# A change to a kernel

A Trainium2 kernel in Tile. Each change is traced through the code before it is run; then its result is given, and at the end why.

## The inputs

From the reference program:

~~~python
D_MODEL = 1024
BATCH = 1
SEQ = 1024
DEPTH = 1
N_META = 16
D_CONV = D_MODEL
CONV_WIDTH = 31
HG_HEADS = 8
HG_DK = 128
HG_DV = D_MODEL // HG_HEADS
D_HK = HG_HEADS * HG_DK
D_HV = HG_HEADS * HG_DV
CHUNK = 64
EPS = 1e-6
SPLIT_SIZES = (D_CONV, D_CONV, D_CONV, D_HK, D_HK, D_HV, D_HV, D_MODEL, D_MODEL)
D_IN = D_CONV * 3 + D_HK * 2 + D_HV * 2 + D_MODEL * 2
_first_inputs = first_inputs
_narrow_inputs = first_inputs
LEFT_CHUNKS = 8
BAND = (LEFT_CHUNKS + 1) * CHUNK
ATT_HEAD_DIM = 64
ATT_HEADS = D_MODEL // 128
ATT_WIDTH = ATT_HEADS * ATT_HEAD_DIM
REL_CLIP = 128
CONV_CH = D_MODEL // 4
CONV_K = 3
SG_WIDTH = D_MODEL // 4
SG_GROUPS = 4
SG_GROUP_DIM = SG_WIDTH // SG_GROUPS
SG_BLOCK = 128
GROUP_DIM = 64
MIX_WIDTH = ATT_WIDTH + CONV_CH + SG_WIDTH
N_GROUPS = MIX_WIDTH // GROUP_DIM
IN_WIDTH = 3 * ATT_WIDTH + 3 * CONV_CH + 2 * SG_WIDTH
D_FF = 4 * D_MODEL
_first_inputs_2 = second_inputs
_narrow_inputs_2 = second_inputs
D_MIX = D_MODEL
OFF_Q = 0
def setup_inputs(seed=0):
    out = dict(first_inputs(seed))
    for name, value in second_inputs(seed + 1).items():
        if name != "x":
            out[name + "_2"] = value
    for name, value in third_inputs(seed + 2).items():
        if name != "x":
            out[name + "_3"] = value
    return out
def setup_inputs(seed=0):
    import zlib
    import numpy as np
    out = dict(_drawn_inputs(seed))
    spreads = {}
    factors = {'rel_bias_2': 2.765}
    for name, (base, spread) in spreads.items():
        noise = np.random.default_rng([zlib.crc32(name.encode()), seed]).standard_normal(out[name].shape)
        drawn = base * np.exp(spread * noise) if base else spread * noise
        out[name] = __import__('jax').numpy.asarray(drawn.astype(out[name].dtype))
    for name, factor in factors.items():
        out[name] = (out[name] * factor).astype(out[name].dtype)
    return out
~~~

## The kernel

This version passes the check below. Parts that the changes do not touch are left out, as marked.

~~~python
from contextlib import ExitStack
import numpy as np
import concourse.bass as bass
from concourse import mybir
F32 = mybir.dt.float32
F32R = mybir.dt.float32r
I32 = mybir.dt.int32
AF = mybir.ActivationFunctionType
ALU = mybir.AluOpType
AX = mybir.AxisListType
PSUM = bass.MemoryType.PSUM
DRAM = bass.MemoryType.DRAM
T = 1024
NM = 16
TM = T + NM
KT = 8
OPS = ("P1", "P2", "P5", "P6", "P7", "P4", "P3")
HALF = 512
XA = NM + HALF
SLOT = 4 * (14 + TM)
WN = 8 * 264
WSPLIT = 4
ALPHA = 2.0 ** 0.25
T2 = ((0, HALF), (HALF, HALF))
NEG = -1e30
VEC_SIZES = (
# ... lines 27 to 31 left out
VECS = {}
NV = 0
# ... lines 34 to 36 left out
class Body:
    def __init__(self, ctx, tc, ins, out):
# ... lines 39 to 41 left out
        self.const = e(tc.tile_pool(name="const", bufs=1))
        self.wp = e(tc.tile_pool(name="wp", bufs=2))
        self.hs = e(tc.tile_pool(name="hs", bufs=8))
        self.dr = e(tc.tile_pool(name="dr", bufs=1, space=DRAM))
        self.psd = e(tc.tile_pool(name="psd", bufs=4, space=PSUM))
        self.pss = e(tc.tile_pool(name="pss", bufs=4, space=PSUM))
        self.wk = e(tc.tile_pool(name="wk", bufs=2))
        nc = self.nc
        c = self.const
        self.vecs = c.tile([128, NV], F32, name="vecs")
        nc.sync.dma_start(out=self.vecs, in_=self.i["vecs"])
        self.ones = c.tile([128, 128], F32, name="ones")
        nc.vector.memset(self.ones, 1.0)
        self.eps6 = c.tile([128, 1], F32, name="eps6")
        nc.vector.memset(self.eps6, 1e-6)
        self.eps5 = c.tile([128, 1], F32, name="eps5")
        nc.vector.memset(self.eps5, 1e-5)
        self.one1 = c.tile([128, 1], F32, name="one1")
        nc.vector.memset(self.one1, 1.0)
    def phase(self, name, bufs=2):
        self.end_phase()
        self.ph = ExitStack()
        self.pw = self.ph.enter_context(self.tc.tile_pool(name="pw" + name, bufs=bufs))
        return self.pw
    def end_phase(self):
        if getattr(self, "ph", None) is not None:
            self.ph.close()
        self.ph = None
    def hp(self):
        return self.tc.high_priority(3000)
    def vec(self, name, j=None, n=1):
        o, k = VECS[name]
        if j is None:
            return self.vecs[:, o:o + k]
        return self.vecs[:, o + j:o + j + n]
    def slot(self, shape, dt=F32, name="slot"):
        return self.hs.tile(shape, dt, tag="slot", name=name)
    def halves(self, name, dt=F32):
        return [self.slot([128, KT, HALF], dt, name=f"{name}{j}") for j in range(2)]
    def weights(self, aps):
        self.wq = list(aps)
        self.wready = []
        self.wnext()
    def wnext(self):
        if not self.wq:
            return
        ap = self.wq.pop(0)
        nc = self.nc
        n = ap.shape[-1]
        with self.tc.high_priority(400):
            raw = self.wp.tile([128, WN], F32, tag="wraw", name="wraw", bufs=1)[:, :n]
            nc.sync.dma_start(out=raw, in_=ap)
            hi = self.wp.tile([128, WN], F32R, tag="whi", name="whi")[:, :n]
            lo = self.wp.tile([128, WN], F32R, tag="wlo", name="wlo")[:, :n]
            for o in range(0, n, n // WSPLIT):
                c = slice(o, o + n // WSPLIT)
                self.split(raw[:, c], hi[:, c], lo[:, c])
        self.wready.append((hi, lo))
    def wget(self, ahead=True):
        if not self.wready:
            self.wnext()
        r = self.wready.pop(0)
        if ahead:
            self.wnext()
        return r
    def split(self, src, hi, lo):
        self.nc.scalar.copy(out=hi, in_=src)
        self.nc.vector.tensor_tensor(out=lo, in0=src, in1=hi.bitcast(F32), op=ALU.subtract)
    def mm3(self, ps, w, x, first, last):
        mm = self.nc.tensor.matmul
        mm(ps, w[0], x[0], start=first, stop=False)
        mm(ps, w[0], x[1], start=False, stop=False)
        mm(ps, w[1], x[0], start=False, stop=last)
    def psum_d(self):
        return self.psd.tile([128, 512], F32, tag="d", name="psd")
    def psum_s(self):
        return self.pss.tile([128, 512], F32, tag="s", name="pss")
    def dense(self, w, f, x, t0=0, n=HALF, kt=KT, ks=None):
        ps = self.psum_d()[:, :n]
        v = [a.rearrange("p (f k c) -> p f k c", k=kt, c=128) for a in w]
        ks = list(ks or range(kt))
        for k in ks:
            y = x(k) if callable(x) else [a[:, k] for a in x]
            self.mm3(ps, [a[:, f, k] for a in v], [a[:, t0:t0 + n] for a in y], k == ks[0], k == ks[-1])
        return ps
    def dense_tok(self, w, x, t0, n=128):
        nf = w[0].shape[-1] // 8
        ps = self.psum_d()[:n, :nf]
        if nf == 256:
            v = [a.rearrange("p (f k c) -> p k f c", k=KT, c=128) for a in w]
        else:
            v = [a.rearrange("p (k c) -> p k c", k=KT) for a in w]
        for k in range(KT):
            self.mm3(ps, [a[:, k, t0:t0 + n] for a in x], [a[:, k] for a in v], k == 0, k == KT - 1)
        return ps
    def colsum(self, src, lhsT=None):
        ps = self.psum_s()[:, :src.shape[-1]]
        self.nc.tensor.matmul(ps, self.ones if lhsT is None else lhsT, src, start=True, stop=True)
        return ps
    def rstd(self, dst, src, scale, eps):
        self.nc.scalar.activation(out=dst, in_=src, func=AF.Sqrt, scale=scale, bias=eps[:dst.shape[0]])
        self.nc.vector.reciprocal(out=dst, in_=dst)
        return dst
    def t(self, tag="t", n=512, dt=F32):
        return self.wk.tile([128, XA], dt, tag=tag, name=tag, bufs=1 if tag == "acc" else 2)[:, :n]
    def p(self, tag, n=TM, **kw):
        return self.pw.tile([128, n], F32, tag=tag, name=tag, **kw)
    def squares(self, c, scale=None):
        V, S = self.nc.vector, self.nc.scalar
        acc = None
        for k in range(KT):
            sq = self.t("acc" if k == 0 else "t")
            kw = {} if scale is None else {"scale": scale[:, k:k + 1]}
            S.activation(out=sq, in_=c(k) if callable(c) else c[:, k], func=AF.Square, **kw)
            if k:
                V.tensor_tensor(out=acc, in0=acc, in1=sq, op=ALU.add)
            else:
                acc = sq
        return acc
    def columns(self, acc):
        n = acc.shape[-1] // 128
        ps = self.psum_s()[:, 0:n]
        for i in range(n):
            self.nc.tensor.matmul(ps[:, i:i + 1], acc[:, 128 * i:128 * i + 128], self.ones[:, 0:1], start=True, stop=True)
        return ps
    def row(self, col):
        n = col.shape[-1]
        ps = self.psum_s()[:, :128 * n]
        for i in range(n):
            self.nc.tensor.matmul(ps[:, 128 * i:128 * i + 128], col[:, i:i + 1].to_broadcast([128, 128]), self.ident,
                                  start=True, stop=True)
        return ps
    def head_wide(self, col):
        wide = self.t("r")
        self.nc.scalar.copy(out=wide.rearrange("p (m c) -> p m c", c=64), in_=col.unsqueeze(2).to_broadcast([128, 8, 64]))
        return wide
    def head_rows(self, wide):
        ps = self.psum_s()
        for m in range(4):
            c = slice(128 * m, 128 * m + 128)
            self.nc.tensor.matmul(ps[:, c], wide[:, c], self.ident, start=True, stop=True)
        return ps
    def col(self):
        return self.wk.tile([128, 4], F32, tag="col", name="col", bufs=8)
    def split_scaled(self, src, scale, hi, lo):
        self.nc.scalar.activation(out=hi, in_=src, func=AF.Copy, scale=scale)
        self.nc.vector.scalar_tensor_tensor(out=lo, in0=src, scalar=scale, in1=hi.bitcast(F32), op0=ALU.mult, op1=ALU.subtract)
    def layernorm_T(self, c, eps, tag="t"):
        V, S = self.nc.vector, self.nc.scalar
        acc = self.t("acc")
        V.tensor_tensor(out=acc, in0=c(0), in1=c(1), op=ALU.add)
        for k in range(2, KT):
            V.tensor_tensor(out=acc, in0=acc, in1=c(k), op=ALU.add)
        mu = self.col()
        S.activation(out=mu, in_=self.columns(acc), func=AF.Copy, scale=1.0 / 1024)
        mu = self.row(mu)
        acc = self.t("acc")
        for k in range(KT):
            V.tensor_tensor(out=c(k), in0=c(k), in1=mu, op=ALU.subtract)
            sq = acc if k == 0 else self.t(tag)
            S.activation(out=sq, in_=c(k), func=AF.Square)
            if k:
                V.tensor_tensor(out=acc, in0=acc, in1=sq, op=ALU.add)
        r = self.row(self.rstd(self.col(), self.columns(acc), 1.0 / 1024, eps))
        for k in range(KT):
            V.tensor_tensor(out=c(k), in0=c(k), in1=r, op=ALU.mult)
    def split_halves(self, src, name, shape=None):
        Y = []
        for hf in range(2):
            y = [self.slot([128, KT, HALF], F32R, name=f"{name}{hf}{j}") for j in range(2)]
            for k in range(KT):
                self.split(src(hf, k), y[0][:, k], y[1][:, k])
            Y.append(y)
        return Y
    def order(self):
        i = self.i
        W = i["w_in"]
# ... lines 219 to 228 left out
        W = i["w_in_2"]
# ... lines 230 to 236 left out
    def run(self):
        nc = self.nc
        self.weights(self.order())
        self.ident = self.const.tile([128, 128], F32, name="ident")
        nc.sync.dma_start(out=self.ident, in_=self.i["ident"])
        H = self.block1()
        self.block3(*self.block2(H))
        self.end_phase()
    def out_proj(self, Y, w_name, ks, res, alpha, post, start=None, each=None):
        V = self.nc.vector
        H, kept = [], {}
        for hf in range(2):
# ... lines 249 to 251 left out
            for p in (2, 3, 1, 0) if hf else range(4):
                w = kept[p] if p in kept else self.wget(hf == 1 or p < 3)
                if hf == 0 and p > 1:
                    kept[p] = w
                for j in range(2):
                    kt = 2 * p + j
                    xr = self.t("xr")
                    with self.hp():
                        self.nc.gpsimd.dma_start(out=xr, in_=res(hf, kt))
                    ps = self.dense(w, j, Y[hf], ks=ks)
                    with self.hp():
                        if alpha is None:
                            V.tensor_tensor(out=h[:, kt], in0=ps, in1=xr, op=ALU.add)
                        else:
                            V.scalar_tensor_tensor(out=h[:, kt], in0=xr, scalar=alpha, in1=ps, op0=ALU.mult, op1=ALU.add)
                    if each is not None:
                        each(hf, kt, h[:, kt])
                if hf == 1 and p == 2:
                    self.wnext()
            if post is not None:
                post(hf, h)
            H.append(h)
        return H
    def mlp_up(self, B, H, up, late=None):
        nc = self.nc
        V, S, PE = nc.vector, nc.scalar, nc.tensor
        self.phase("m", 4)
        hd = self.dr.tile([128, 4, 7, 4, HALF], F32, name="hd")
        def activate(dst, src=None):
            S.activation(out=dst, in_=dst if src is None else src, func=AF.Relu)
            S.activation(out=dst, in_=dst, func=AF.Square)
            return dst
        def store(p, name, src):
            nc.gpsimd.dma_start(out=hd[:, p // 4, OPS.index(name), p % 4], in_=src)
        def sums(p, b11, b12, b21, b22):
            t2, t3, t4 = (self.p("v", HALF) for _ in range(3))
            V.tensor_tensor(out=t3, in0=b22, in1=b12, op=ALU.subtract)
            V.tensor_tensor(out=b12, in0=b12, in1=b11, op=ALU.subtract)
            V.tensor_tensor(out=t2, in0=b22, in1=b12, op=ALU.subtract)
            V.tensor_tensor(out=t4, in0=b21, in1=t2, op=ALU.subtract)
            for name, x in (("P7", t3), ("P5", b12), ("P6", t2), ("P4", t4)):
                store(p, name, x)
        ws = [self.wget(), self.wget(False)]
        hid = {}
        for hf in range(2):
            if hf:
                (b11, b21), (b12, b22) = ([h[:, 4 * kh:4 * kh + 4] for kh in range(2)] for h in H)
                TT = [self.slot([128, 2, 4, HALF], F32R, name=f"T{j}") for j in range(1, 3)]
# ... lines 300 to 315 left out
            for p in range(2):
                for j in range(2):
                    ps = self.dense(ws[p], j, lambda k: [B[hf][k // 4][:, x, k % 4] for x in range(2)])
                    with self.hp():
                        h = hid[j, hf, p] = activate(self.t((("t", "r"), ("xr", "acc"))[hf][j]), ps)
                        if (j, hf) != (0, 1):
                            store(p, {(0, 0): "P1", (1, 0): "P2", (1, 1): "P3"}[j, hf], h)
                if hf:
                    sums(p, *(hid[j, x, p] for j in range(2) for x in range(2)))
        T1, T2, T3, T4 = TT
        (B11, B21), (B12, B22) = B
        moving = {"P1": B11, "P2": B21, "P3": B22, "P4": T4, "P5": T1, "P6": T2, "P7": T3}
        NS = 14
        seq = [(n, name) for n in range(NS) for name in OPS]
        st = [{} for _ in range(NS)]
        ring = []
        def load(n):
            if n < NS:
                raw = self.wp.tile([128, WN], F32, tag="wraw", name="wraw", bufs=1)[:, :2048]
                nc.sync.dma_start(out=raw, in_=self.i[up][2 + n])
                st[n]["A"] = {(f + 1, k + 1): raw[:, 1024 * f + 512 * k:1024 * f + 512 * k + 512] for f in range(2) for k in range(2)}
        def prepare(i):
            n, name = seq[i]
            z = st[n]
            if i % 2 == 0:
                tag = ("whi", "wlo")[i // 2 % 2]
                ring.append(self.wp.tile([128, WN], F32R, tag=tag, name=tag)[:, :2048].rearrange("p (o x c) -> p o x c", o=2, x=2))
            op = z[name] = ring[-1][:, i % 2]
            A = z["A"]
            def combine(key, x, y, o, dst=None):
                z[key] = self.p("s", HALF) if dst is None else dst
                V.tensor_tensor(out=z[key], in0=x, in1=y, op=o)
            if name == "P5":
                combine("S", A[2, 1], A[2, 2], ALU.add)
            elif name == "P6":
                combine("S", z["S"], A[1, 1], ALU.subtract, z["S"])
            elif name == "P7":
                combine("S3", A[1, 1], A[2, 1], ALU.subtract)
            elif name == "P3":
                combine("S4", A[1, 2], z["S"], ALU.subtract)
            src = {"P1": A[1, 1], "P2": A[1, 2], "P3": z.get("S4"), "P4": A[2, 2], "P5": z.get("S"), "P6": z.get("S"),
                   "P7": z.get("S3")}[name]
            self.split(src, op[:, 0], op[:, 1])
            if name == "P3":
                load(n + 1)
        def product(i):
            n, name = seq[i]
            z = st[n]
            ps = z["ps"] = self.psum_s() if i % 2 else self.psum_d()
            w, x = z[name], moving[name]
            for k in range(4):
                c = slice(128 * k, 128 * k + 128)
                self.mm3(ps, [w[:, y, c] for y in range(2)], [x[:, y, k] for y in range(2)], k == 0, k == 3)
            def add(dst, src, ps=ps):
                V.tensor_tensor(out=dst, in0=ps, in1=src, op=ALU.add)
                return dst
            with self.hp():
                if name == "P1":
                    z["P1s"] = self.t("r")
                    S.copy(out=z["P1s"], in_=ps)
                elif name == "P2":
                    z["B11"] = activate(add(self.t("t"), z["P1s"]))
                    store(n + 2, "P1", z["B11"])
                elif name == "P5":
                    z["P5s"] = ps
                elif name == "P6":
                    z["U2"] = add(self.t("xr"), z["P1s"])
                elif name == "P7":
                    z["U3"] = add(self.t("acc"), z["U2"])
                    add(z["U2"], z["U2"], z["P5s"])
                    z["B22"] = activate(add(self.t("r"), z["U3"], z["P5s"]))
                    store(n + 2, "P3", z["B22"])
                elif name == "P4":
                    z["B21"] = activate(add(z["U3"], z["U3"]))
                    store(n + 2, "P2", z["B21"])
                elif name == "P3":
                    z["B12"] = activate(add(z["U2"], z["U2"]))
            if name == "P3":
                sums(n + 2, z["B11"], z["B12"], z["B21"], z["B22"])
        AHEAD = 6
        load(0)
        for i in range(-AHEAD, len(seq)):
            if i + AHEAD < len(seq):
                with self.tc.high_priority(200):
                    prepare(i + AHEAD)
            if i >= 0:
                product(i)
        return hd
    def mlp_down(self, hd, res, alpha, down, done, tokens=False, step=None):
        nc = self.nc
        V, S = nc.vector, nc.scalar
        sums = [self.slot([128, 2, 4, HALF], name=f"sum{j}") for j in range(2)]
        u2, c11, c22, u3 = (x[:, j] for x in sums for j in range(2))
        saved = [self.slot([128, 2, 4 * HALF], name=f"S{j}") for j in range(2)]
        seq = [(name, c) for name in OPS for c in range(4)]
        blocks = {"P1": (0,), "P2": (1,), "P5": (2, 3), "P6": (0,), "P7": (0, 2), "P4": (3,), "P3": (1,)}
        A, ops, banks = {}, {}, {}
        def fetch(i):
            name, c = seq[i]
            A[i] = self.slot([128, 2, 4 * HALF], name="A")
            for j, x in enumerate(blocks[name]):
                nc.sync.dma_start(out=A[i][:, j], in_=down[c, x])
        def prepare(i):
            name, c = seq[i]
            raw = [self.p("v" if i % 2 else "s", HALF) for _ in range(4)]
            for k in range(4):
                nc.gpsimd.dma_start(out=raw[k], in_=hd[:, c, OPS.index(name), k])
            x = self.slot([128, 2, 4, HALF], F32R, name="Bx")
            w = [self.wp.tile([128, WN], F32R, tag=tag, name=tag)[:, :4 * HALF] for tag in ("whi", "wlo")]
            t = A.pop(i)
            s = saved[c // 2][:, c % 2]
            dst, a, b, o = {"P5": (s, t[:, 0], t[:, 1], ALU.add), "P6": (s, s, t[:, 0], ALU.subtract),
                            "P7": (t[:, 0], t[:, 0], t[:, 1], ALU.subtract), "P3": (t[:, 0], t[:, 0], s, ALU.subtract),
                            }.get(name, (t[:, 0], None, None, None))
            for k in range(4):
                u = slice(HALF * k, HALF * k + HALF)
                if a is not None:
                    V.tensor_tensor(out=dst[:, u], in0=a[:, u], in1=b[:, u], op=o)
                self.split(dst[:, u], w[0][:, u], w[1][:, u])
                self.split(raw[k], x[:, 0, k], x[:, 1, k])
            ops[i] = w, x
        def add(dst, x, y):
            V.tensor_tensor(out=dst, in0=x, in1=y, op=ALU.add)
        def residual(dst, src, hf, fh, m):
            i, j = (hf, fh) if tokens else (fh, hf)
            xr = self.t("xr")
            nc.gpsimd.dma_start(out=xr, in_=res[:, 4 * i + m, HALF * j:HALF * j + HALF])
            V.scalar_tensor_tensor(out=dst, in0=xr, scalar=alpha, in1=src, op0=ALU.mult, op1=ALU.add)
        def evacuate(name, m, ps):
            if name == "P1":
                S.copy(out=u2[:, m], in_=ps)
                residual(c11[:, m], ps, 0, 0, m)
            elif name == "P2":
                add(c11[:, m], ps, c11[:, m])
                done(0, 0, m, c11[:, m])
            elif name == "P5":
                S.copy(out=c22[:, m], in_=ps)
            elif name == "P6":
                add(u2[:, m], ps, u2[:, m])
            elif name == "P7":
                add(u3[:, m], ps, u2[:, m])
                add(u2[:, m], u2[:, m], c22[:, m])
                add(c22[:, m], c22[:, m], u3[:, m])
                residual(u3[:, m], u3[:, m], 0, 1, m)
                residual(c22[:, m], c22[:, m], 1, 1, m)
                residual(u2[:, m], u2[:, m], 1, 0, m)
                done(1, 1, m, c22[:, m])
            elif name == "P4":
                add(u3[:, m], ps, u3[:, m])
                done(0, 1, m, u3[:, m])
            elif name == "P3":
                add(u2[:, m], ps, u2[:, m])
                done(1, 0, m, u2[:, m])
        def product(i):
            name, c = seq[i]
            w, x = ops.pop(i)
            if c == 0:
                banks[name] = [(self.psum_s if OPS.index(name) % 2 else self.psum_d)() for _ in range(4)]
            if step is not None:
                step(name, c)
            for m in range(4):
                ps = banks[name][m]
                for k in range(4):
                    if tokens:
                        a = [x[:, y, k, 128 * m:128 * m + 128] for y in range(2)]
                        b = [y[:, HALF * k:HALF * k + HALF] for y in w]
                    else:
                        a = [y[:, HALF * k + 128 * m:HALF * k + 128 * m + 128] for y in w]
                        b = [x[:, y, k] for y in range(2)]
                    self.mm3(ps, a, b, c == 0 and k == 0, c == 3 and k == 3)
                if c == 3:
                    with self.hp():
                        evacuate(name, m, ps)
        fetch(0)
        fetch(1)
        for i in range(-1, len(seq)):
            if i + 1 < len(seq):
                with self.tc.high_priority(100):
                    prepare(i + 1)
                    if i + 3 < len(seq):
                        fetch(i + 3)
            if i >= 0:
                product(i)
        self.wnext()
        return [[c11, u3], [u2, c22]]
    def block1(self):
        nc, tc = self.nc, self.tc
        V, S = nc.vector, nc.scalar
        wk = self.phase("1", 4)
        HV = ((0, XA), (XA, HALF))
        X = []
        for hf, (t0, n) in enumerate(HV):
            xf = self.slot([128, KT, n], name="xf")
            for k in range(0, KT, 2):
                nc.sync.dma_start(out=xf[:, k:k + 2], in_=self.i["xT"][:, k:k + 2, t0:t0 + n])
            r = self.t("r", n)
            halves = [slice(u0, u0 + n // 2) for u0 in range(0, n, n // 2)]
            ps = [self.psum_s()[:, :n // 2] for u in halves]
            for k in range(KT):
                sq = self.p("A")[:, :n]
                S.activation(out=sq, in_=xf[:, k], func=AF.Square)
                for u, q in zip(halves, ps):
                    nc.tensor.matmul(q, self.ones, sq[:, u], start=k == 0, stop=k == KT - 1)
            for u, q in zip(halves, ps):
                self.rstd(r[:, u], q, 1.0 / 1024, self.eps6)
            x = [self.slot([128, KT, n], F32R, name=f"X{hf}{j}") for j in range(2)]
            for k in range(KT):
                V.scalar_tensor_tensor(out=xf[:, k], in0=xf[:, k], scalar=self.vec("norm_g", k), in1=r,
                                       op0=ALU.mult, op1=ALU.mult)
                self.split(xf[:, k], x[0][:, k], x[1][:, k])
            X.append(x)
        ALL = ((0, 0, 0, 264), (264, 0, 264, 264), (XA, 1, 0, HALF))
        NOM = ((0, 0, NM, HALF), (HALF, 1, 0, HALF))
        lb = self.const.tile([128, 4, 8], F32, name="lb")
        V.tensor_tensor(out=lb[:, 0], in0=self.vec("lb0"), in1=self.vec("lb1"), op=ALU.max)
        for j in range(2):
            V.tensor_tensor(out=lb[:, 1 + j], in0=self.vec(f"lb{j}"), in1=lb[:, 0], op=ALU.subtract)
            S.activation(out=lb[:, 1 + j], in_=lb[:, 1 + j], func=AF.Exp)
        V.tensor_tensor(out=lb[:, 2], in0=lb[:, 1], in1=lb[:, 2], op=ALU.add)
        V.reciprocal(out=lb[:, 2], in_=lb[:, 2])
        V.tensor_tensor(out=lb[:, 0], in0=lb[:, 1], in1=lb[:, 2], op=ALU.mult)
        V.tensor_scalar(out=lb[:, 3], in0=lb[:, 0], scalar1=-1.0, scalar2=1.0, op0=ALU.mult, op1=ALU.add)
        od = self.dr.tile([128, KT, T], F32, name="od")
        gates = [self.dr.tile([128, KT, T], F32, name=nm) for nm in ("mconv", "mrec")]
        CA = [self.slot([128, 4, 14 + TM], name=f"CA{j}") for j in range(2)]
        for j in range(2):
            nc.gpsimd.memset(CA[j][:, :, 0:14], 0.0)
        C = lambda hf, k: CA[k // 4][:, k % 4, HALF * hf:HALF * hf + HALF]
        sa = self.slot([128, 2304 + 1152 + 448 + 128], name="hgA")
# ... lines 545 to 554 left out
        for hp in range(4):
# ... lines 556 to 560 left out
            for j in range(2):
# ... lines 562 to 566 left out
                V.tensor_scalar(out=k, in0=f, scalar1=-1.0, scalar2=1.0, op0=ALU.mult, op1=ALU.add)
                ks.append(k)
            wq = self.wget()
            for j in range(2):
# ... lines 571 to 573 left out
            for m in range(9):
                hf, t0, n = (0, 0, NM) if m == 8 else (0, NM + 128 * m, 128) if m < 4 else (1, 128 * (m - 4), 128)
                S.copy(out=v[:n, m], in_=self.dense_tok(wi, X[hf], t0, n))
            for j in range(2):
                self.hgrn_head(2 * hp + j, fs[j], ks[j], qs[j], v[:, :, 128 * j:128 * j + 128], attn, masks, kT, st, ob, od)
            wb, wa = self.wget(), self.wget()
            for j in range(2):
# ... lines 581 to 590 left out
                with tc.high_priority(-100000):
                    for t0, n in T2:
                        c = self.t("acc")
                        S.activation(out=c, in_=a[:, t0:t0 + n], func=AF.Identity, scale=self.vec("conv_w", 31 * kt),
                                     bias=self.vec("conv_b", kt))
# ... lines 596 to 608 left out
        O = self.halves("O")
# ... lines 610 to 621 left out
        for hf in range(2):
            self.layernorm_T(lambda k: C(hf, k), self.eps6, "xr")
            for k in range(KT):
                S.activation(out=C(hf, k), in_=C(hf, k), func=AF.Silu, scale=self.vec("ln_g", k), bias=self.vec("ln_b", k))
        zd = self.dr.tile([128, KT, T], F32, name="zd")
# ... lines 627 to 635 left out
        def convolved():
            for hf in range(2):
                for k in range(KT):
                    g = self.t("r")
                    nc.gpsimd.dma_start(out=g, in_=zd[:, k, HALF * hf:HALF * hf + HALF])
                    c = C(hf, k)
                    V.tensor_tensor(out=c, in0=c, in1=g, op=ALU.mult)
        M = None
        for src, gate in ((lambda hf, k: O[hf][:, k], gates[1]), (C, gates[0])):
            Y = self.split_halves(src, "Y")
            first = M is None
            if first:
                M = self.halves("M")
                convolved()
            for p in range(4):
                w = self.wget()
                for j in range(2):
                    kt = 2 * p + j
                    for hf, (t0, n) in enumerate(T2):
                        g = self.t("xr")
                        with self.hp():
                            nc.gpsimd.dma_start(out=g, in_=gate[:, kt, t0:t0 + n])
# ... lines 658 to 663 left out
        Y = self.split_halves(lambda hf, k: M[hf][:, k], "Ym")
        self.end_phase()
        gg = self.const.tile([128, 8], F32, name="gg")
        V.tensor_tensor(out=gg, in0=self.vec("final_g"), in1=self.vec("mix_g"), op=ALU.mult)
        self.x2 = self.dr.tile([128, KT, T], F32, name="x2")
        self.N = []
        H = self.out_proj(Y, "w_out", range(KT), lambda hf, kt: self.i["xT"][:, kt, NM + HALF * hf:NM + HALF * hf + HALF], None, None,
                          lambda hf: self.N.append([self.slot([128, KT, HALF], F32R, name=f"N{hf}{j}") for j in range(2)]),
                          lambda hf, kt, h: self.split_scaled(h, gg[:, kt:kt + 1], self.N[hf][0][:, kt], self.N[hf][1][:, kt]))
        self.rc, self.rb = [], []
        for hf, h in enumerate(H):
# ... lines 675 to 679 left out
            V.tensor_tensor(out=r2, in0=r1, in1=r2, op=ALU.mult)
            self.rc.append(r2)
            rb = self.t("xr")
            S.copy(out=rb, in_=self.row(r2))
            self.rb.append(rb)
            rb = self.row(r1)
            for k in range(KT):
                V.scalar_tensor_tensor(out=h[:, k], in0=h[:, k], scalar=self.vec("final_g", k), in1=rb, op0=ALU.mult, op1=ALU.mult)
                nc.gpsimd.dma_start(out=self.x2[:, k, HALF * hf:HALF * hf + HALF], in_=h[:, k])
    def hgrn_head(self, h, f, k, q, v, attn, masks, kT, st, ob, od):
        nc = self.nc
        V, S, PE = nc.vector, nc.scalar, nc.tensor
        unit = lambda m: slice(NM + 128 * m, NM + 128 * m + 128)
        G, g0 = f, NM
        for lv in range(7):
            L = 1 << lv
# ... lines 696 to 709 left out
            V.tensor_tensor(out=kv, in0=kv, in1=gk[:, :, 1:2].to_broadcast([128, n2, L]), op=ALU.mult)
            G2 = self.t("xr", n2)
            V.tensor_tensor(out=G2, in0=gk[:, :, 0], in1=gk[:, :, 1], op=ALU.mult)
            G, g0 = G2, (NM // (2 * L) if o0 == 0 else 0)
        ps = self.psum_s()
        PE.transpose(ps[:NM, :128], k[:, 0:NM], self.ident)
        S.copy(out=kT[:NM, 8], in_=ps[:NM, :128])
        for b in range(2):
            ps = self.psum_s()
            for i in range(4):
                PE.transpose(ps[:, 128 * i:128 * i + 128], k[:, unit(4 * b + i)], self.ident)
            S.copy(out=kT[:, 4 * b:4 * b + 4], in_=ps)
        ps = self.psum_s()
        PE.matmul(ps[:, :128], kT[:NM, 8], v[:NM, 8], start=True, stop=True)
        S.copy(out=st[0], in_=ps[:, :128])
        for b in range(2):
            ps = self.psum_s()
# ... lines 727 to 733 left out
        for b in range(2):
# ... lines 735 to 742 left out
            o = ob[:, 512 * b:512 * b + 512]
            S.copy(out=o, in_=ps)
            sq = self.t("r")
            S.activation(out=sq, in_=ps, func=AF.Square)
# ... lines 747 to 749 left out
    def block2(self, _):
        nc, tc = self.nc, self.tc
        V, S, PE = nc.vector, nc.scalar, nc.tensor
        N = self.N
        wk = self.phase("2", 2)
        rb, rc = self.rb, self.rc
        sgw = self.t("acc").rearrange("p (g t) -> p g t", g=4)
        nc.sync.dma_start(out=sgw, in_=self.i["sg_w"])
        tril = wk.tile([128, 128], F32, name="tril", bufs=1)
        nc.sync.dma_start(out=tril, in_=self.i["tri"])
        V.tensor_tensor(out=sgw, in0=sgw, in1=tril.unsqueeze(1).to_broadcast([128, 4, 128]), op=ALU.mult)
        vt = self.slot([128, 8, 512], name="vt")
        ws = [self.wget(), self.wget()]
        for hf in range(2):
            for p in range(2):
                for m in range(4 * hf, 4 * hf + 4):
                    ps = self.dense_tok(ws[p], N[hf], 128 * (m % 4))
                    with self.hp():
                        S.copy(out=vt[:, m, 256 * p:256 * p + 256], in_=ps)
        for m in range(8):
            S.activation(out=vt[:, m], in_=vt[:, m], func=AF.Copy, scale=rc[m // 4][:, m % 4:m % 4 + 1])
        blk = wk.tile([128, 2], F32, name="blk", bufs=1)
# ... lines 772 to 776 left out
        def project(i):
            w = self.wget()
            for hf in range(2):
                for j in range(2):
                    ps = self.dense(w, j, N[hf])
                    hi, lo = (qk[i % 2][:, j, x, HALF * hf:HALF * hf + HALF] for x in range(2))
                    a = self.t("t")
                    V.scalar_tensor_tensor(out=a, in0=ps, scalar=0.125 if j == 0 else 1.0, in1=rb[hf], op0=ALU.mult, op1=ALU.mult)
                    self.split(a, hi, lo)
                    yield
# ... lines 787 to 806 left out
        def values(i, e, m, s):
# ... lines 808 to 811 left out
            for o in range(0, nk, 4):
                l = min(4, nk - o)
                ps = self.psum_s()
                for j in range(l):
                    PE.transpose(ps[:, 128 * j:128 * j + 128], s[:, 128 * (o + j):128 * (o + j) + 128], self.ident)
                (S.copy if m % 2 or o else V.tensor_copy)(out=pT[:, 128 * o:128 * (o + l)], in_=ps[:, :128 * l])
            if nk < 5:
                ps = self.psum_s()
            ps = ps[rows, 128:256]
            for j in range(nk):
                PE.matmul(ps, vt[:, m + 1 - nk + j, 64 * h:64 * h + 64], pT[:, 128 * j:128 * j + 128],
                          start=j == 0, stop=j == nk - 1)
            (V.tensor_copy if m % 2 else S.copy)(out=ya[rows, i, 128 * m:128 * m + 128], in_=ps)
        def normalise(i, ss):
            ps = self.psum_s()[:, 0:16]
# ... lines 827 to 844 left out
        for i in range(4):
# ... lines 846 to 849 left out
            for e in range(2):
                bias = self.p("bias", 640)
                nc.sync.dma_start(out=bias, in_=self.i["bias"][2 * i + e])
                for m in range(8):
# ... lines 854 to 858 left out
                    last = u
                    if e == 0 and m == 2 and i:
                        behind = normalise(i - 1, ss0)
                    if m % 3 == 2:
# ... lines 863 to 882 left out
        bs = wk.tile([128, 8, 6], F32, name="bs", bufs=1)
        mv = wk.tile([128, 8, 2], F32, name="mv", bufs=1)
# ... lines 885 to 898 left out
        gr = wk.tile([128, 8, 4], F32, name="gr", bufs=1)
# ... lines 900 to 934 left out
        Z = []
        for hf in range(2):
            z = [self.slot([128, KT, HALF], F32R, name=f"Z{hf}{j}") for j in range(2)]
            Z.append(z)
            for k in range(4):
                self.split(ya[:, k, HALF * hf:HALF * hf + HALF], z[0][:, k], z[1][:, k])
# ... lines 941 to 967 left out
        res = self.dr.tile([128, KT, T], F32, name="res")
        B = []
        def post(hf, h):
            r = self.row(self.rstd(self.col(), self.columns(self.squares(h)), 1.0 / 1024, self.eps6))
            B.append([self.slot([128, 2, 4, HALF], F32R, name=f"B{hf}{j}") for j in range(2)])
            for k in range(KT):
                V.scalar_tensor_tensor(out=h[:, k], in0=h[:, k], scalar=self.vec("mlp_g", k), in1=r, op0=ALU.mult, op1=ALU.mult)
                b = B[hf][k // 4]
                self.split(h[:, k], b[:, 0, k % 4], b[:, 1, k % 4])
        Hn = self.out_proj(Z, "w_out_2", (0, 1, 2, 3, 6, 7, 4, 5), lambda hf, kt: self.x2[:, kt, HALF * hf:HALF * hf + HALF], None, post,
                          each=lambda hf, kt, h: nc.gpsimd.dma_start(out=res[:, kt, HALF * hf:HALF * hf + HALF], in_=h))
        self.x3 = self.dr.tile([128, KT, T], F32, name="x3")
        g = self.vec("fin2_g")
        squares, tiles = {}, []
        def operand(hf, kt, h):
            if len(self.N) == hf:
                self.N.append([self.slot([128, KT, HALF], F32R, name=f"N{hf}{j}") for j in range(2)])
            self.split_scaled(h, g[:, kt:kt + 1], self.N[hf][0][:, kt], self.N[hf][1][:, kt])
        def done(hf, fh, m, h):
            first = hf not in squares
            if first:
                squares[hf] = self.t("r" if hf else "acc")
            sq = squares[hf] if first else self.t("t")
            S.activation(out=sq, in_=h, func=AF.Square)
            if not first:
                V.tensor_tensor(out=squares[hf], in0=squares[hf], in1=sq, op=ALU.add)
            if (hf, fh) == (1, 0):
                operand(hf, m, h)
            else:
                tiles.append((hf, 4 * fh + m, h))
        def step(name, c):
            if name == "P3" and c > 1:
                for x in tiles:
                    if x[0] == c - 2:
                        operand(*x)
        H = self.mlp_down(self.mlp_up(B, Hn, "w_up_2"), res, 1.0, self.i["w_down_2"], done, step=step)
        self.rc, self.rb = [], []
        def scale(hf):
            r = self.rstd(self.col(), self.columns(squares[hf]), 1.0 / 1024, self.eps6)
            rb = self.t("r")
            S.copy(out=rb, in_=self.row(r))
            self.rc.append(r)
            self.rb.append(rb)
        def store(hf):
            for k in range(KT):
                h = H[hf][k // 4][:, k % 4]
                V.scalar_tensor_tensor(out=h, in0=h, scalar=g[:, k:k + 1], in1=self.rb[hf], op0=ALU.mult, op1=ALU.mult)
            for k in range(0, KT, 4):
                nc.gpsimd.dma_start(out=self.x3[:, k:k + 4, HALF * hf:HALF * hf + HALF], in_=H[hf][k // 4])
        return scale, store
    def block3(self, scale, store):
        nc, tc = self.nc, self.tc
        V, S, PE = nc.vector, nc.scalar, nc.tensor
        X, rb, rc = self.N, self.rb, self.rc
        wk = self.phase("3", 2)
        one = lambda name, shape: wk.tile(shape, F32, name=name, bufs=1)
# ... lines 1024 to 1029 left out
        for hf in range(2):
            for m in range(4 * hf, 4 * hf + 4):
                ps = self.dense_tok(ws[0], X[hf], 128 * (m % 4))
                with self.hp():
                    S.copy(out=v1[:, m, 0:2, 0:128], in_=ps[:, 0:256].rearrange("p (h c) -> p h c", h=2))
                    V.tensor_copy(out=gt[:, m], in_=ps[:, 256:264])
            scale(hf)
            for m in range(4 * hf, 4 * hf + 4):
                ps = self.dense_tok(ws[1], X[hf], 128 * (m % 4))
                with self.hp():
                    S.copy(out=v1[:, m, 2:4, 0:128], in_=ps.rearrange("p (h c) -> p h c", h=2))
        for m in range(8):
            r = rc[m // 4][:, m % 4:m % 4 + 1]
            V.scalar_tensor_tensor(out=gt[:, m], in0=gt[:, m], scalar=r, in1=bg, op0=ALU.mult, op1=ALU.add)
            S.activation(out=v1[:, m, :, 0:128], in_=v1[:, m, :, 0:128], func=AF.Copy, scale=r)
        for hf in range(2):
# ... lines 1046 to 1052 left out
        V.tensor_scalar(out=c3(lf), in0=gt[:, :, 4:8], scalar1=-1.0, scalar2=None, op0=ALU.mult)
        V.tensor_tensor(out=c3(l2), in0=gt[:, :, 4:8], in1=c3(lf), op=ALU.min)
        S.activation(out=l2, in_=l2, func=AF.Exp)
        S.activation(out=l2, in_=l2, func=AF.Ln, bias=self.one1)
        V.tensor_scalar_min(out=c3(lf), in0=gt[:, :, 4:8], scalar1=0.0)
        V.tensor_tensor(out=lf, in0=lf, in1=l2, op=ALU.subtract)
        ps = self.psum_s()
        PE.matmul(ps[:, :32], tri, lf, start=True, stop=True)
        a, b = one("a", [128, 32]), one("b", [128, 32])
        S.copy(out=a, in_=ps[:, :32])
        V.tensor_tensor(out=c3(b), in0=gt[:, :, 0:4], in1=c3(a), op=ALU.subtract)
        rows = one("rows", [32, 2, 128])
        ps = self.psum_s()
        PE.transpose(ps[:32, 0:128], b, self.ident)
        PE.transpose(ps[:32, 128:256], a, self.ident)
        S.copy(out=rows, in_=ps[:32, 0:256].rearrange("p (j t) -> p j t", j=2))
        cm = one("cm", [32, 128])
        V.tensor_tensor_scan(out=cm, data0=rows[:, 0], data1=rows[:, 0], initial=-3.0e38, op0=ALU.max, op1=ALU.max)
        ps = self.psum_s()
        PE.transpose(ps[:1, 0:32], rows[:, 1, 127:128], self.ident[:32, :32])
        PE.transpose(ps[:1, 32:64], cm[:, 127:128], self.ident[:32, :32])
        r1 = one("r1", [1, 6, 32])
        S.copy(out=r1[:, 0:2], in_=ps[:1, 0:64].rearrange("p (j t) -> p j t", j=2))
        V.tensor_tensor(out=r1[:, 1], in0=r1[:, 0], in1=r1[:, 1], op=ALU.add)
        for h in range(4):
# ... lines 1078 to 1080 left out
        V.tensor_copy(out=r1[:, 3, 4:32], in_=r1[:, 2, 0:28])
        V.tensor_tensor(out=r1[:, 4], in0=r1[:, 0], in1=r1[:, 3], op=ALU.add)
        V.tensor_tensor(out=r1[:, 4], in0=r1[:, 4], in1=r1[:, 2], op=ALU.subtract)
        S.activation(out=r1[:, 4], in_=r1[:, 4], func=AF.Exp)
        V.tensor_tensor(out=r1[:, 5], in0=r1[:, 0], in1=r1[:, 2], op=ALU.subtract)
        ps = self.psum_s()
        PE.matmul(ps[:, :96], self.ones[0:1, :], r1[:, 3:6].rearrange("p j t -> p (j t)"), start=True, stop=True)
        bc = one("bc", [128, 3, 32])
        S.copy(out=bc, in_=ps[:, :96].rearrange("p (j t) -> p j t", j=3))
        ps = self.psum_s()
        PE.transpose(ps[:, 0:32], cm, self.ident[:32, :32])
        mx, si, em, we = (one(n, [128, 32]) for n in ("mx", "si", "em", "we"))
        V.tensor_tensor(out=mx, in0=ps[:, 0:32], in1=bc[:, 0], op=ALU.max)
        V.tensor_tensor(out=si, in0=bc[:, 0], in1=mx, op=ALU.subtract)
        S.activation(out=si, in_=si, func=AF.Exp)
        V.tensor_tensor(out=em, in0=a, in1=mx, op=ALU.add)
        S.activation(out=em, in_=em, func=AF.Exp, scale=-1.0)
        V.tensor_tensor(out=we, in0=b, in1=bc[:, 2], op=ALU.add)
        S.activation(out=we, in_=we, func=AF.Exp)
        ps = self.psum_s()
        PE.transpose(ps[:32, 0:128], mx, self.ident)
        R = one("R", [32, 128])
        S.activation(out=R, in_=ps[:32, 0:128], func=AF.Copy, scale=-1.0)
        og = self.slot([128, 4, T], name="og")
        hh = self.slot([128, 8, 4, 128], name="hh")
        for h in range(4):
# ... lines 1107 to 1146 left out
            for g in ((0, 1, 2), (3, 4, 5), (6, 7)):
# ... lines 1148 to 1150 left out
                for i, c in enumerate(g):
# ... lines 1152 to 1157 left out
                    if c < 7:
# ... lines 1159 to 1163 left out
                        else:
                            S.copy(out=cs[:, 1], in_=pc)
                i0 = 1 if g[0] == 0 else 0
                if i0:
                    S.copy(out=nd[:, 0], in_=pn[:, 0])
                V.tensor_tensor(out=nd[:, g[i0]:g[-1] + 1], in0=pn[:, i0:], in1=it[:, i0:n], op=ALU.add)
            den = nd[:, :, 128]
# ... lines 1171 to 1202 left out
                    src = dst
                d = s1[:, 1 + (g + 1) % 2, 16:]
                V.scalar_tensor_tensor(out=d, in0=src[:, 16:], scalar=1.0 / win, in1=s1[:, 0, 16:], op0=ALU.mult, op1=ALU.subtract)
                V.tensor_tensor(out=src[:, 16:32], in0=src[:, 16:32], in1=inv[:, g], op=ALU.mult)
                V.tensor_tensor(out=d[:, 0:16], in0=src[:, 16:32], in1=s1[:, 0, 16:32], op=ALU.subtract)
                for hf in range(2):
                    ps = self.psum_s()
                    PE.matmul(ps, wpl[:, g], d[:, HALF * hf:HALF * hf + HALF], start=True, stop=True)
                    S.activation(out=yp[:, g, HALF * hf:HALF * hf + HALF], in_=ps, func=AF.Copy, scale=self.vec("pool_s", g))
        for p in range(2):
            w = self.wget()
            for j in range(2):
                h = 2 * p + j
                for hf in range(2):
                    o = og[:, h, HALF * hf:HALF * hf + HALF]
                    V.tensor_tensor(out=o, in0=self.dense(w, j, X[hf]), in1=rb[hf], op=ALU.mult)
                    S.activation(out=o, in_=o, func=AF.Sigmoid)
                    ps = self.psum_s()
                    for i in range(4):
                        PE.transpose(ps[:, 128 * i:128 * i + 128], hh[:, 4 * hf + i, h], self.ident)
                    V.scalar_tensor_tensor(out=o, in0=ps, scalar=self.vec("hn_g", h), in1=o, op0=ALU.mult, op1=ALU.mult)
        Z = []
        for hf in range(2):
            z = [self.slot([128, KT, HALF], F32R, name=f"Zm{hf}{j}") for j in range(2)]
            for k in (4, 5, 6, 7, 0, 1, 2, 3):
                self.split((og if k < 4 else yp)[:, k % 4, HALF * hf:HALF * hf + HALF], z[0][:, k], z[1][:, k])
            Z.append(z)
        self.end_phase()
        B = []
        res = self.dr.tile([128, 8, 1024], F32, name="res")
        def post(hf, h):
            self.layernorm_T(lambda k: h[:, k], self.eps5)
            B.append([self.slot([128, 2, 4, HALF], F32R, name=f"B{hf}{j}") for j in range(2)])
            for k in range(KT):
                S.activation(out=h[:, k], in_=h[:, k], func=AF.Identity, scale=self.vec("ln1_g", k), bias=self.vec("ln1_b", k))
                b = B[hf][k // 4]
                self.split(h[:, k], b[:, 0, k % 4], b[:, 1, k % 4])
        H = self.out_proj(Z, "w_out_3", (4, 5, 6, 7, 0, 1, 2, 3), lambda hf, kt: self.x3[:, kt, HALF * hf:HALF * hf + HALF], ALPHA, post)
        def turn(hf):
            for m in range(4):
                for fh in range(2):
                    ps = self.psum_s()
                    for k in range(4):
                        PE.transpose(ps[:, 128 * k:128 * k + 128], H[hf][:, 4 * fh + k, 128 * m:128 * m + 128], self.ident)
                    t = self.t("xr")
                    S.copy(out=t, in_=ps)
                    nc.gpsimd.dma_start(out=res[:, 4 * hf + m, HALF * fh:HALF * fh + HALF], in_=t)
        turn(0)
        hd = self.mlp_up(B, H, "w_ff1_3", lambda: turn(1))
        gb = self.wp.tile([128, WN], F32, tag="wraw", name="ln2", bufs=1)[:, :2048].rearrange("p (j c) -> p j c", j=2)
        nc.sync.dma_start(out=gb, in_=self.i["ln2"])
        bs, mv = self.p("bs", 8 * 12, bufs=1).rearrange("p (c h s) -> p c h s", c=8, h=2), self.p("mv", 8 * 3, bufs=1).rearrange("p (c s) -> p c s", c=8)
        tiles = {}
        def done(hf, fh, m, y):
            c = 4 * hf + m
            V.bn_stats(out=bs[:, c, fh], in_=y)
            if c not in tiles:
                tiles[c] = fh, y
                return
            mu, r, s = (mv[:, c, j:j + 1] for j in range(3))
            V.bn_aggr(out=mv[:, c, 0:2], in_=bs[:, c])
            self.rstd(r, r, 1.0, self.eps5)
            V.tensor_scalar(out=s, in0=mu, scalar1=r, scalar2=-1.0, op0=ALU.mult, op1=ALU.mult)
            for fh, y in (tiles[c], (fh, y)):
                u = slice(HALF * fh, HALF * fh + HALF)
                S.activation(out=y, in_=y, func=AF.Identity, scale=r, bias=s)
                V.tensor_tensor(out=y, in0=y, in1=gb[:, 0, u], op=ALU.mult)
                nc.gpsimd.tensor_tensor(out=y, in0=y, in1=gb[:, 1, u], op=ALU.add)
                nc.sync.dma_start(out=self.out[:, c, u], in_=y)
        self.mlp_down(hd, res, ALPHA, self.i["w_ff2_3"], done, True)
def pairs(w, nf=2):
    k, n = w.shape
    kt = 16 // nf
    return np.ascontiguousarray(
        w.reshape(k // (128 * kt), kt, 128, n // (128 * nf), nf, 128).transpose(0, 3, 2, 4, 1, 5).reshape(-1, 128, 2048))
def cols(v):
    return v.reshape(-1, 128).T
def layout(d):
    a = {}
    xm = np.concatenate([d["meta_tokens"], d["x"][0]], axis=0)
    a["xT"] = np.ascontiguousarray(xm.T.reshape(8, 128, TM).transpose(1, 0, 2))
    a["w_in"] = pairs(d["w_in"][0]).reshape(9, 4, 128, 2048)
    for n in ("w_conv_out", "w_rec_out", "w_out", "w_out_2", "w_up_2", "w_out_3", "w_ff1_3"):
        a[n] = pairs(d[n][0])
    for n in ("w_down_2", "w_ff2_3"):
        a[n] = np.ascontiguousarray(d[n][0].reshape(4, 4, 2, 128, 2, 512).transpose(0, 4, 2, 3, 1, 5).reshape(4, 4, 128, 2048))
    w = d["w_in_2"][0]
    il = lambda q, k: np.concatenate([q.reshape(1024, 4, 1, 128), k.reshape(1024, 4, 1, 128)], axis=2).reshape(1024, 1024)
    a["w_in_2"] = pairs(np.concatenate([il(w[:, 0:512], w[:, 512:1024]), w[:, 1024:]], axis=1))
    w = d["w_in_3"][0]
# ... lines 1293 to 1326 left out
    for lv in range(7):
        L = 1 << lv
        ms.append((s // (2 * L) == c // L) & (s % (2 * L) < L))
    a["masks"] = np.ascontiguousarray(np.stack(ms, axis=1)).astype(np.int32)
    win = np.array([2, 4, 8, 16])[:, None]
# ... lines 1332 to 1334 left out
def kernel(**inputs):
# ... lines 1336 to 1340 left out
    aps = {n[3:-5]: nc.dram_tensor(n, v.shape, mybir.dt.from_np(v.dtype), kind="ExternalInput").ap() for n, v in arrays.items()}
    out = nc.dram_tensor("out_0_dram", (128, 8, 1024), F32, kind="ExternalOutput").ap()
# ... lines 1343 to 1349 left out
~~~

## The check

Each version is built for the chip and then run in the instruction-level simulator with its race detector on. The run must end, and the outputs must be finite and agree with the reference within bounds. A version can fail by a data race, a semaphore race, a deadlock, NaN or inf, wrong values, a read of memory that it has not written, or a refusal by the build. The simulator fills memory that was never written with NaN and refuses most reads of bytes that still belong to an earlier tile. Tile gives a tile its slot at its first write; tiles of one tag take their slots in the order in which the code first writes them, while other ready work may be reordered; a deadlock over slots is found when the kernel is built.

## Change 1, to the kernel above

~~~diff
--- before.py
+++ after.py
@@ -404,9 +404,7 @@
     def mlp_down(self, hd, res, alpha, down, done, tokens=False, step=None):
         nc = self.nc
         V, S = nc.vector, nc.scalar
-        sums = [self.slot([128, 2, 4, HALF], name=f"sum{j}") for j in range(2)]
-        u2, c11, c22, u3 = (x[:, j] for x in sums for j in range(2))
-        saved = [self.slot([128, 2, 4 * HALF], name=f"S{j}") for j in range(2)]
+        H, saved = [], []
         seq = [(name, c) for name in OPS for c in range(4)]
         blocks = {"P1": (0,), "P2": (1,), "P5": (2, 3), "P6": (0,), "P7": (0, 2), "P4": (3,), "P3": (1,)}
         A, ops, banks = {}, {}, {}
@@ -423,7 +421,9 @@
             x = self.slot([128, 2, 4, HALF], F32R, name="Bx")
             w = [self.wp.tile([128, WN], F32R, tag=tag, name=tag)[:, :4 * HALF] for tag in ("whi", "wlo")]
             t = A.pop(i)
-            s = saved[c // 2][:, c % 2]
+            if name == "P5" and c % 2 == 0:
+                saved.append(self.slot([128, 2, 4 * HALF], name="S"))
+            s = saved[c // 2][:, c % 2] if saved else None
             dst, a, b, o = {"P5": (s, t[:, 0], t[:, 1], ALU.add), "P6": (s, s, t[:, 0], ALU.subtract),
                             "P7": (t[:, 0], t[:, 0], t[:, 1], ALU.subtract), "P3": (t[:, 0], t[:, 0], s, ALU.subtract),
                             }.get(name, (t[:, 0], None, None, None))
@@ -442,6 +442,7 @@
             nc.gpsimd.dma_start(out=xr, in_=res[:, 4 * i + m, HALF * j:HALF * j + HALF])
             V.scalar_tensor_tensor(out=dst, in0=xr, scalar=alpha, in1=src, op0=ALU.mult, op1=ALU.add)
         def evacuate(name, m, ps):
+            u2, c11, c22, u3 = H
             if name == "P1":
                 S.copy(out=u2[:, m], in_=ps)
                 residual(c11[:, m], ps, 0, 0, m)
@@ -454,12 +455,6 @@
                 add(u2[:, m], ps, u2[:, m])
             elif name == "P7":
                 add(u3[:, m], ps, u2[:, m])
-                add(u2[:, m], u2[:, m], c22[:, m])
-                add(c22[:, m], c22[:, m], u3[:, m])
-                residual(u3[:, m], u3[:, m], 0, 1, m)
-                residual(c22[:, m], c22[:, m], 1, 1, m)
-                residual(u2[:, m], u2[:, m], 1, 0, m)
-                done(1, 1, m, c22[:, m])
             elif name == "P4":
                 add(u3[:, m], ps, u3[:, m])
                 done(0, 1, m, u3[:, m])
@@ -471,6 +466,10 @@
             w, x = ops.pop(i)
             if c == 0:
                 banks[name] = [(self.psum_s if OPS.index(name) % 2 else self.psum_d)() for _ in range(4)]
+            if (name, c) == ("P1", 2):
+                for j in range(2):
+                    t = self.slot([128, 2, 4, HALF], name=f"sum{j}")
+                    H.extend((t[:, 0], t[:, 1]))
             if step is not None:
                 step(name, c)
             for m in range(4):
@@ -486,6 +485,14 @@
                 if c == 3:
                     with self.hp():
                         evacuate(name, m, ps)
+                if (name, c) == ("P7", 3):
+                    u2, _, c22, u3 = (h[:, m] for h in H)
+                    add(u2, u2, c22)
+                    add(c22, c22, u3)
+                    residual(u3, u3, 0, 1, m)
+                    residual(c22, c22, 1, 1, m)
+                    residual(u2, u2, 1, 0, m)
+                    done(1, 1, m, c22)
         fetch(0)
         fetch(1)
         for i in range(-1, len(seq)):
@@ -497,6 +504,7 @@
             if i >= 0:
                 product(i)
         self.wnext()
+        u2, c11, c22, u3 = H
         return [[c11, u3], [u2, c22]]
     def block1(self):
         nc, tc = self.nc, self.tc
@@ -1244,8 +1252,8 @@
                     ps = self.psum_s()
                     for k in range(4):
                         PE.transpose(ps[:, 128 * k:128 * k + 128], H[hf][:, 4 * fh + k, 128 * m:128 * m + 128], self.ident)
-                    t = self.t("xr")
-                    S.copy(out=t, in_=ps)
+                    t = self.t(("xr", "t", "r")[m % 3])
+                    (V.tensor_copy if hf and fh else S.copy)(out=t, in_=ps)
                     nc.gpsimd.dma_start(out=res[:, 4 * hf + m, HALF * fh:HALF * fh + HALF], in_=t)
         turn(0)
         hd = self.mlp_up(B, H, "w_ff1_3", lambda: turn(1))
~~~

### Trace

1. Hunks in diff order.
 - `mlp_down` head: the `sum0/sum1` and `S0/S1` tile() calls go; `H, saved = [], []` replace them (tag "slot", 8 bufs).
 - `prepare`: at P5, c = 0 and 2, a slot tile "S" is appended; `s` is None while `saved` is empty.
 - `evacuate`: unpacks `u2, c11, c22, u3 = H`; the P7 branch loses six lines.
 - `product`: at (P1, 2) the sum tiles are made; at (P7, 3) the six lines run per m, outside `self.hp()`.
 - End: unpack for the return.
 - `turn`: the staging tile moves from tag "xr" to `("xr", "t", "r")[m % 3]`; the copy goes to VectorE when `hf and fh`.

2. Is every sum name bound to the same bytes? Before, `x[:, j] for x in sums for j in range(2)` gave u2 = sum0[:,0], c11 = sum0[:,1], c22 = sum1[:,0], u3 = sum1[:,1]. The new `H.extend((t[:, 0], t[:, 1]))`, run twice, gives the same list. It is filled in product(2), and the first `evacuate` is in product(3), where c == 3. The unpack finds four entries.

3. Does moving the tile() calls change slot order? A slot is given at first write. sum0 is first written by `S.copy(out=u2[:, m], in_=ps)` at P1 c=3, sum1 at P5 c=3, and S by the P5 `tensor_tensor`, as before. From P5 on, sums take 2 and S takes 2, leaving 4 for A and Bx. At prepare(i+1), A(i+1), A(i+2), Bx(i) and Bx(i+1) make 4; `fetch(i+3)` then takes what A(i+1) gives up after its splits. That sequence moves forward.

4. Is `s` ever None where it is used? P1 and P2 take the `.get` default `(t[:, 0], None, None, None)`. P5 c=0 appends saved[0], c=1 uses it, c=2 appends saved[1], c=3 uses it. P6 reads `s` after P5 wrote all four k slices of it. P3 reads it last. No unwritten read.

5. P7 tail. For each m, `evacuate` does `add(u3[:, m], ps, u2[:, m])`, then the tail does u2 += c22, c22 += u3, three residuals and done(1,1). This is the old order on the same [128, 512] slices. Priority affects only choice among ready work; RAW and WAR on u2, c22, u3 are tracked. The d banks of P7 are still freed by the one line kept in `hp`, so P3's banks do not wait on the tail. P4's `add(u3, ps, u3)` waits on residual(u3), a dependency that points backward in code. No fault here.

6. `turn`, operands: VectorE reads fp32 PSUM and writes fp32 SBUF. The Trainium skill's PSUM page gives VectorE read access at any dtype, with one PSUM input at most; `tensor_copy` has one. Legal.

7. Who holds the tags "t" and "r" when `turn` writes them? `self.t` gives "xr", "t", "r" two bufs each and "acc" one. turn(0) runs before `mlp_up`; its stores to `res` release the tiles, so it drains. turn(1) runs through `late`. The call itself is in lines 300 to 315, which are left out. Printed `mlp_up` lines outside that range never call `late`. The range follows `TT = [...]` in the `if hf:` branch and ends before `for p in range(2)`.

8. Can the slots bound where `late` falls? With hf = 1 there are B (4), H (2) and T1, T2 (2), which is 8 of 8. T3 and T4, unpacked from TT, need two more; H[1] is read by turn(1), so turn(1) precedes them or H cannot be freed. That fits a call in the `if hf:` block, after the hf = 0 trip. A call on the hf = 0 trip is not excluded by the printed lines, though the parameter name and the enclosing branch speak against it.

9. State after hf = 0: `hid[j, hf, p] = activate(self.t((("t", "r"), ("xr", "acc"))[hf][j]), ps)` wrote hid[0,0,0] and hid[0,0,1] to tag "t" (2 of 2), and hid[1,0,0] and hid[1,0,1] to tag "r" (2 of 2). They are read by `sums(p, *(hid[j, x, p] ...))` only on the hf = 1 trip, so all four slots stay held until then. Tag "xr" was left free, which is the tag that the old `turn` used alone.

10. turn(1) by hand. m=0, fh 0 and 1: "xr", two s banks, copied and stored; passes. m=1: two s banks transposed; the copies go to "t", 2 of 2 held by hid[0,0,*], so they stop. m=2: two more s banks; the copies go to "r", 2 of 2 held by hid[1,0,*], so they stop. Tag "s" has 4 bufs, all now full. m=3: target "xr" is free, but `ps = self.psum_s()` finds no bank. No copy for m=3 is possible.

11. Can the hid tiles be released from the other side? sums(0) needs hid[0,1,0], which is in tag "xr". Its first write comes in code after the m=3 writes of turn(1) to "xr", and tiles of one tag are first written in code order. So hid[0,1,0] waits for m=3, m=3 waits for s banks of m=1 and m=2, those wait for "t" and "r", those wait for sums(0) and sums(1), and sums(0) waits for hid[0,1,0]. The d banks and engine priority do not enter this ring, so reordering does not break it.

12. Would the ring need any particular timing? Every link is a slot count, a tag order or a read: "t" 2 of 2, "r" 2 of 2, "s" 4 of 4, "xr" order, and `sums(0)` reading hid[0,1,0]. Given the hf = 1 call, it closes on every schedule. T3 and T4 also wait on H[1], held by the unfinished m=3 transposes.

13. Weighing: the `mlp_down` hunks preserve bytes, order and slot counts. The `turn` hunk puts staging tiles into tags already filled by tiles whose release lies behind a later "xr" write. The forecast is a deadlock over slots found while the kernel is built, before any run. The remaining doubt is the unprinted position of `late`.

Verdict before the run: it deadlocks (chance of passing: 8 in 100).

### Result

The version deadlocked.

~~~text
DeadlockException: Deadlock detected!
Tile t_22270 (needed by I-22271, InstTensorCopy from kernel.py::1256) is waiting for a slot of tag 't' (without tag= or offset=, a tile's tag is its name) of pool 'wk' (bufs=2); all of that tag's slots are held by t_22116, t_22174.
Tile r_22286 (needed by I-22287, InstTensorCopy from kernel.py::1256) is waiting for a slot of tag 'r' (without tag= or offset=, a tile's tag is its name) of pool 'wk' (bufs=2); all of that tag's slots are held by r_22145, r_22203.
Tile pss_22297 (needed by I-22298, InstMatmult from kernel.py::1254) is waiting for a slot of tag 's' of pool 'pss' (bufs=4); all of that tag's slots are held by pss_22265, pss_22273, pss_22281, pss_22289.
Tile A_24606 (needed by I-24607, InstDMACopy from kernel.py::415) is waiting for a slot of tag 'slot' of pool 'hs' (bufs=8); all of that tag's slots are held by B00_21626, B01_21627, B11_21986, H1_21652, T1_22207, T2_22208, T3_22313, T4_22314.
Tile acc_22452 (needed by I-22453, InstActivation from kernel.py::281) is waiting for a slot of tag 'acc' (without tag= or offset=, a tile's tag is its name) of pool 'wk' (bufs=1); all of that tag's slots are held by acc_22384.
Tile psd_22534 (needed by I-22535, InstMatmult from kernel.py::112) is waiting for a slot of tag 'd' of pool 'psd' (bufs=4); all of that tag's slots are held by psd_22331, psd_22399, psd_22427, psd_22496.
Tile wraw_22646 (needed by I-22647, InstDMACopy from kernel.py::335) is waiting for a slot of tag 'wraw' (without tag= or offset=, a tile's tag is its name) of pool 'wp' (bufs=1); all of that tag's slots are held by wraw_22494.
Tile whi_22531 (needed by I-22532, InstTensorCopy from kernel.py::108) is waiting for a slot of tag 'whi' (without tag= or offset=, a tile's tag is its name) of pool 'wp' (bufs=2); all of that tag's slots are held by whi_22469, whi_22482.
[cut]
~~~

## Trying a fix

Steps 9 to 11 found it: `t_22270` and `r_22286` wait at line 1256 behind `t_22116, t_22174` and the two held "r" tiles, and `pss_22297` finds four uncopied banks. The second turn must stage only in "xr"; other printed waits are downstream, and the message is cut.

~~~diff
--- before.py
+++ after.py
@@ -1253,5 +1253,5 @@
                     for k in range(4):
                         PE.transpose(ps[:, 128 * k:128 * k + 128], H[hf][:, 4 * fh + k, 128 * m:128 * m + 128], self.ident)
-                    t = self.t(("xr", "t", "r")[m % 3])
+                    t = self.t("xr" if hf else ("xr", "t", "r")[m % 3])
                     (V.tensor_copy if hf and fh else S.copy)(out=t, in_=ps)
                     nc.gpsimd.dma_start(out=res[:, 4 * hf + m, HALF * fh:HALF * fh + HALF], in_=t)
~~~

With hf = 1, all eight staging tiles use the two "xr" buffers, released by their stores, so every "s" bank drains and hid[0,1,0] can follow. The first turn keeps three tags, and VectorE keeps its copies. The risk is a fault in `mlp_down` that the deadlock hid, but its first writes keep their order and slot counts, so passing is likely. Chance of passing: 91 in 100.

The patched version passed the check.

The run confirms that the ring is gone, though the patched version was not run on a chip. The patch cures the fault for the check and gives up the three-tag spread in the second turn. "The second turn must stage only in "xr"" is too strong: `hid` takes "acc" only when hf = 1. The `mlp_down` hunks passed with the rest, and no run tested them alone.

## Why change 1 failed

The rules that decide it are the slot counts in the code and the check's rule that tiles of one tag are first written in code order. The message prints the waits for slots; the "xr" order and the wait of `sums(0)` are read from the code. Before the change, staging in "xr" alone protected these lines, since no first-trip result holds that tag.

On a chip. The build stops while the instructions are being ordered, so no program exists and nothing reaches a chip.

The trace in hindsight. The forecast was right, and steps 9 to 11 decided it.

Step 12 is false in "T3 and T4 also wait on H[1]": the message lists `T3_22313` and `T4_22314` among the slot holders beside `H1_21652`. By step 8's count of eight, the two slots came from H0 and B10, which are absent from the list. That also undoes the inference in step 8 that turn(1) must precede them "or H cannot be freed".

Step 7 left the position of `late` open, since the call is in left-out lines. The ids settle it: turn(1) tiles such as `pss_22265` fall between `T2_22208` and `T3_22313`.

The patched version passed with the `mlp_down` hunks in it, so no second fault showed behind the deadlock.

To carry over. When a change moves a staging tile to another tag of a shared pool, list which live tiles already fill that tag and whether their release lies behind work that itself waits for the staging loop, as here through the order of first writes to "xr".
